# A change to a kernel

A Trainium2 kernel in raw Bass. Each change is traced through the code before it is run; then its result is given, and at the end why.

## The inputs

From the reference program:

~~~python
D_MODEL = 1024
BATCH = 1
SEQ = 512
DEPTH = 2
DEC_BATCH = 8
DEC_SEQ = 4
PAST_LEN = 4096
PAGE_SIZE = 128
N_A_LAYERS = DEPTH // 2
N_B_LAYERS = DEPTH - N_A_LAYERS
GLA_HEADS = 4
GLA_DK = (D_MODEL // 2) // GLA_HEADS
GLA_DV = D_MODEL // GLA_HEADS
GLA_GATE_RANK = 16
GLA_GATE_TEMP = 16.0
GLA_CHUNK = 64
MLA_HEADS = 8
MLA_NOPE = 128
MLA_ROPE = 64
MLA_V = 128
MLA_Q_RANK = 384
MLA_KV_RANK = 256
ROPE_THETA = 10000.0
Q_BLOCK = 128
FFN_DIM = 2816
CONV_W = 3
EPS = 1e-6
kernel_name = 'yoco_gla_mla_convffn_step'
~~~

The reference program's inputs, by name, type and shape:

~~~text
x_prompt: float32 [1, 512, 1024]
x_sample: float32 [8, 4, 1024]
state_gla: float32 [1, 8, 4, 128, 256]
state_ffn_conv: float32 [2, 8, 2, 2816]
cache_ckv: float32 [320, 128, 256]
cache_krope: float32 [320, 128, 64]
page_table: int32 [8, 32]
norm_mix_pre: float32 [2, 1024]
norm_mix_post: float32 [2, 1024]
norm_ffn_pre: float32 [2, 1024]
norm_ffn_post: float32 [2, 1024]
ffn_w_gate: float32 [2, 1024, 2816]
ffn_w_up: float32 [2, 1024, 2816]
ffn_conv_w: float32 [2, 3, 2816]
ffn_conv_b: float32 [2, 2816]
ffn_w_down: float32 [2, 2816, 1024]
gla_w_q: float32 [1, 1024, 512]
gla_w_k: float32 [1, 1024, 512]
gla_w_v: float32 [1, 1024, 1024]
gla_w_gk1: float32 [1, 1024, 16]
gla_w_gk2: float32 [1, 16, 512]
gla_b_gk: float32 [1, 512]
gla_w_r: float32 [1, 1024, 1024]
gla_norm: float32 [1, 256]
gla_w_o: float32 [1, 1024, 1024]
mla_kv_src_norm: float32 [1024]
mla_w_dkv: float32 [1024, 256]
mla_kv_norm: float32 [256]
mla_w_kr: float32 [1024, 64]
mla_w_uk: float32 [256, 8, 128]
mla_w_uv: float32 [256, 8, 128]
mla_w_dq: float32 [1, 1024, 384]
mla_q_norm: float32 [1, 384]
mla_w_uq: float32 [1, 384, 1536]
mla_w_o: float32 [1, 1024, 1024]
~~~

## The kernel

This version passes the check below. Parts that the changes do not touch are left out, as marked.

~~~python
import numpy as np
import concourse.bass as bass
from concourse import mybir
from contextlib import ExitStack
F32 = mybir.dt.float32
F32R = mybir.dt.float32r
U32 = mybir.dt.uint32
I32 = mybir.dt.int32
ALU = mybir.AluOpType
ACT = mybir.ActivationFunctionType
AX = mybir.AxisListType
P = 128
D = 1024
DC = D // P
SEQ, NSEQ, TS = 512, 8, 4
NS = NSEQ * TS
NT = SEQ + NS
HALF = NT // 2
# ... lines 19 to 24 left out
H_M, NOPE, ROPE, VD = 8, 128, 64, 128
QR, KVR = 384, 256
QC, KC = QR // P, KVR // P
FF = 2816
FC = FF // P
PAST, PAGE = 4096, 128
NPG = PAST // PAGE
ROW = KVR + ROPE
# ... lines 33 to 45 left out
P_G1, P_G2, P_F0A, P_F0B, P_M1, P_UQ, P_UK, P_UV, P_M3, P_F1A, P_F1B, P_END = np.cumsum(
    [0, 25, 8, 2 * FC, 16, 6, 4, 2, 2, 8, 2 * FC, 16]).tolist()
T_G1, T_G2, T_F0A, T_F0B, T_M1, T_UQ, T_UK, T_UV, T_M3, T_F1A, T_F1B, T_END = np.cumsum(
    [0, 25, 8, 2 * FC, 8, 6, 12, 8, 8, 8, 2 * FC, 8]).tolist()
SQ_BASE = [0, 8, 16, 24, 32, 40, 42, 45, 53, 61]
SQ_LEN = [8, 8, 8, 8, 8, 2, 3, 8, 8, 8]
class Steps:
    def __init__(self, eng, sem):
        self.eng, self.sem, self.n, self.i, self.per = eng, sem, 0, None, 0
# ... lines 55 to 63 left out
    def leave(self, turns):
        assert self.n == self.n0 + self.per, (self.n - self.n0, self.per)
        self.n = self.n0 + self.per * turns
        self.i = None
def trunk_program(nc, io):
    ctx = ExitStack()
    with ctx:
        def sem(name):
            return ctx.enter_context(nc.semaphore(name))
# ... lines 73 to 90 left out
        ones = keep("ones", [P, P])
        rstd_x = keep("rstd_x", [P, 2, HALF])
        rstd_y = keep("rstd_y", [P, 2, HALF])
        ssq = keep("ssq", [P, 2, HALF])
        scr_off = pos[0]
        sq = keep("sq", [P, 2, NT])
        tb = keep("tb", [P, 2, NT])
        A0 = pos[0]
        xg_h = at("xg_h", A0, [P, DC, NT], F32R)
        xg_l = at("xg_l", A0 + 17408, [P, DC, NT], F32R)
        Z = A0 + 34816
# ... lines 102 to 104 left out
        y_mix = at("y_mix", Z, [P, DC, NT])
# ... lines 106 to 114 left out
        S = at("S", G, [P, H_G, 2, DV])
# ... lines 116 to 130 left out
        a_h = at("a_h", Z, [P, FC, NT], F32R)
        a_l = at("a_l", Z + 47872, [P, FC, NT], F32R)
        y_ffn = at("y_ffn", A0, [P, DC, NT])
# ... lines 134 to 186 left out
        lin = ctx.enter_context(nc.psum_tensor("lin", [P, 4, 512], F32))
        px = ctx.enter_context(nc.psum_tensor("px", [P, 4, 512], F32))
        banks = [lin[:, k, :] for k in range(4)] + [px[:, k, :] for k in range(4)]
        def col(name, k=0, n=1):
            return par[:, PCOL[name] + k:PCOL[name] + k + n]
        raw_ready = [sem("raw_ready0"), sem("raw_ready1")]
        w_hi, w_lo = sem("w_hi"), sem("w_lo")
        w_used = sem("w_used")
        evac = sem("evac")
        mid = sem("mid")
        x_in = [sem(f"x_in{k}") for k in range(4)]
        cst, id_in = sem("cst"), sem("id_in")
        gla_in = sem("gla_in")
        xh_done, xl_done = sem("xh_done"), sem("xl_done")
        sq_done, sq_used = sem("sq_done"), sem("sq_used")
# ... lines 202 to 207 stand in the diff
        flat = lambda ap: ap.rearrange("p a b -> p (a b)")
        z_ps, z_free, sp_a, sp_done, b_done, e_done, dl_done, d_done, qkd = (sem(n) for n in (
            "z_ps", "z_free", "sp_a", "sp_done", "b_done", "e_done", "dl_done", "d_done", "qkd"))
        vt_ps, vt_free, silu_done = sem("vt_ps"), sem("vt_free"), sem("silu_done")
        a_ps, kdt_ps, am_done, kdt_done, ds_ps, int0_ps, o_ps, s_upd = (sem(n) for n in (
            "a_ps", "kdt_ps", "am_done", "kdt_done", "ds_ps", "int0_ps", "o_ps", "s_upd"))
        osq, oln, ors, on_done, ot_ps, og_done, oh_done, ol_done = (sem(n) for n in (
            "osq", "oln", "ors", "on_done", "ot_ps", "og_done", "oh_done", "ol_done"))
        qem_done, kdm_done, dss_ps, ss_upd, gla_out, mz = (sem(n) for n in (
            "qem_done", "kdm_done", "dss_ps", "ss_upd", "gla_out", "mz"))
        st_in, st_out = [sem(f"st_in{k}") for k in range(3)], [sem(f"st_out{k}") for k in range(3)]
        cs_in, us_done, c_done, gelu_done, g2_done, ah_done, al_done, cb_out, v_step, p_step = (sem(n) for n in (
            "cs_in", "us_done", "c_done", "gelu_done", "g2_done", "ah_done", "al_done", "cb_out", "v_step", "p_step"))
        mla_in, wk_in, ck_norm, ckh_done, ckl_done, cqh_done, cql_done, rot_ps, rot_done, kv_out = (sem(n) for n in (
            "mla_in", "wk_in", "ck_norm", "ckh_done", "ckl_done", "cqh_done", "cql_done", "rot_ps", "rot_done", "kv_out"))
        qa_ps, qa_out, qa_done, qr_done, ckn_ps, ckn_done = (sem(n) for n in ("qa_ps", "qa_out", "qa_done", "qr_done", "ckn_ps", "ckn_done"))
        sc_ps, mx_done, pe_done, pn_done, pt_ps, pt_done, pv_ps, mh_done, ml_done = (sem(n) for n in (
            "sc_ps", "mx_done", "pe_done", "pn_done", "pt_ps", "pt_done", "pv_ps", "mh_done", "ml_done"))
        ids_in = sem("ids_in")
        pg_ready = [sem(f"pg_ready{k}") for k in range(len(pages))]
        pg_odd = [sem(f"pg_odd{k}") for k in range(len(pages))]
        t_ps, ta_done, tv_done, tr_done, qk_ps, sm_done, ex_done, scale_done, pts_ps, pts_done, ptn_done, pvg_ps, o_done = (
            sem(n) for n in ("t_ps", "ta_done", "tv_done", "tr_done", "qk_ps", "sm_done", "ex_done", "scale_done", "pts_ps",
# ... lines 231 to 237 left out
        tile_signal = {}
# ... lines 239 to 243 left out
        for t0, t1, p0, per in ((T_UQ, T_UK, P_UQ, 3), (T_UK, T_M3, P_UK, 4)):
# ... lines 245 to 252 left out
        def latent(g, j, lo=0, hi=KVR):
            first = j * ROW + (ROPE if j % 2 else 0)
# ... lines 255 to 278 left out
        def turned(g, part):
            return 5 * (g // 2) + 2 * (g % 2) + part
        def with_new(u):
            return u + 1 + (u + 1) // 2
        BY_PAIR = (2, 4, 8)
        DVE_LAST = (0, 3, 6)
        LAG = 4
        def sums_before(n):
            return sum(k not in BY_PAIR for k in range(n))
# ... lines 288 to 293 stand in the diff
            def load_panel(p, src):
                slot = p % 2
                if p >= 2:
                    sp_.wait_ge(w_lo, p - 1)
                sp_.dma_start(w_raw[:, slot, 0:src.shape[-1]], src).then_inc(raw_ready[slot], 16)
            def load_run(src, p0, s0, count):
                if count % 2:
                    load_panel(p0, src[s0])
                    p0, s0 = p0 + 1, s0 + 1
                with sp_.Fori(0, count // 2) as i:
                    for k in range(2):
                        sp_.wait_ge(w_lo, i * 2 + (p0 + k - 1))
                        sp_.dma_start(w_raw[:, (p0 + k) % 2, 0:src.shape[-1]],
                                      src[i * 2 + (s0 + k)]).then_inc(raw_ready[(p0 + k) % 2], 16)
            sp_.dma_start(par[:], io["par"]).then_inc(cst, 16)
            sp_.dma_start(ones[:], io["consts"][:, 128:256]).then_inc(cst, 16)
# ... lines 310 to 378 left out
            for c_ in range(DC):
                before = sum(k < c_ for k in DVE_LAST)
                if c_ in DVE_LAST:
                    sp_.wait_ge(xv_done, before + 1)
                else:
                    sp_.wait_ge(x_done, 3 * DC + c_ - before + 1)
# ... lines 385 to 389 left out
        def _(pool):
            g = nc.gpsimd
            def split_lo(p):
# ... lines 393 to 396 left out
                g.tensor_tensor(w_l[:, p % 2, 0:n], w_raw[:, p % 2, 0:n], w_h[:, p % 2, 0:n].bitcast(F32), ALU.subtract).then_inc(w_lo, 1)
            def split_lo_at(i, step_, p, chunks):
                pool.wait_ge(w_hi, i * step_ + (p + 1))
                n = P * chunks
                g.tensor_tensor(w_l[:, p % 2, 0:n], w_raw[:, p % 2, 0:n], w_h[:, p % 2, 0:n].bitcast(F32), ALU.subtract).then_inc(w_lo, 1)
# ... lines 402 to 408 stand in the diff
                if layer:
                    pool.wait_ge(cb_out, 16)
                def chunk(i, f):
                    at_f = lambda base_, per: base_ + per * f if i is None else i * per + (base_ + per)
                    ch = f if i is None else i + 1
                    if i is None and f == 0:
                        split_lo(pa + 2)
                    pool.wait_ge(evac, at_f(ta + 1, 2))
                    if i is not None or f or layer:
# ... lines 418 to 467 left out
        def _(act):
            fn = nc.scalar.activation
            def split_hi(p, cols=None):
                if p >= P_END:
                    return
                act.wait_ge(raw_ready[p % 2], 16 * (p // 2 + 1))
                if p >= 2:
                    act.wait_ge(w_used, p - 1)
                n = P * chunks_of(p)
                fn(w_h[:, p % 2, 0:n], w_raw[:, p % 2, 0:n], ACT.Copy).then_inc(w_hi, 1)
            def split_hi_at(i, step, p, chunks):
                act.wait_ge(raw_ready[p % 2], i * (8 * step) + 16 * (p // 2 + 1))
                act.wait_ge(w_used, i * step + (p - 1))
                n = P * chunks
                fn(w_h[:, p % 2, 0:n], w_raw[:, p % 2, 0:n], ACT.Copy).then_inc(w_hi, 1)
            def split_x(out, ch, gain, n):
                fn(out[:, ch, :], x[:, ch, :], ACT.Copy, scale=gain).then_inc(xh_done, 1)
            def square(i, src):
                if i >= 2:
                    act.wait_ge(sq_used, i - 1)
                fn(sq[:, i % 2, :], src, ACT.Square).then_inc(sq_done, 1)
            def log_exp_table():
                nc.scalar.preload_act_table_set("natural_log_exp_and_others")
            def rstd(n, width, out):
                act.wait_ge(sq_used, SQ_BASE[n] + SQ_LEN[n])
# ... lines 493 to 498 stand in the diff
            for ch in range(DC):
                act.wait_ge(x_in[ch // 2], 16)
                split_x(xg_h, ch, col("mix_pre", ch), ch)
                square(ch, x[:, ch, :])
                if ch == LAG:
                    split_hi(1)
            for p in range(P_G2):
                split_hi(p + 2)
                if p == 0:
                    rstd(0, D, rstd_x)
                if p in (1, 3, 5, 7):
# ... lines 510 to 515 left out
                    fn(sp[:], sp[:], ACT.Exp, scale=-1.0).then_inc(sp_a, 1)
                    act.wait_ge(sp_a, 2 * h + 2)
                    fn(sp[:], sp[:], ACT.Ln, bias=ones[:, 0:1]).then_inc(sp_done, 1)
# ... lines 519 to 542 left out
            def output_stat(n):
                w = unit(n)[3]
                act.wait_ge(o_ps, n + 1)
                fn(junk[0:w, :], o_bank[n % 2][0:w, 0:DV], ACT.Square, accum_out=ostat[0:w, 0, n:n + 1]).then_inc(osq, 1)
                act.wait_ge(osq, n + 1)
                fn(ostat[0:w, 1, n:n + 1], ostat[0:w, 0, n:n + 1], ACT.Ln, scale=1.0 / DV, bias=par[0:w, PCOL["eps"]:PCOL["eps"] + 1]).then_inc(oln, 1)
                act.wait_ge(oln, n + 1)
                fn(ostat[0:w, 2, n:n + 1], ostat[0:w, 1, n:n + 1], ACT.Exp, scale=-0.5).then_inc(ors, 1)
            def output_hi(n):
                i, h, tok, w = unit(n)
                act.wait_ge(og_done, 2 * n + 2)
                fn(xg_h[:, 2 * h:2 * h + 2, tok], og[:, n % 2, :, 0:w], ACT.Copy).then_inc(oh_done, 1)
            log_exp_table()
            act.wait_ge(w_used, P_G2)
# ... lines 557 to 559 left out
                    keys_by_token(n + 1)
                if n >= 1:
                    output_stat(n - 1)
                if n >= 2:
                    output_hi(n - 2)
# ... lines 565 to 584 stand in the diff
                split_hi_next = lambda k: split_hi(pa + k)
                def chunk(i, f, steady):
                    if i is None:
                        split_hi(pa + 2 * f + 2)
                    else:
                        split_hi_at(i, 2, pa + 2 + 2, 8)
                    if i is None and f == 0:
                        rstd(n_stat, D, rstd_x)
                        split_hi(pa + 3)
                    act.wait_ge(c_done, 2 * f0 + 2 * f + 2 if i is None else i * 2 + (2 * f0 + 4))
                    if i is not None or f or layer:
                        act.wait_ge(evac, ta + 2 * f if i is None else i * 2 + (ta + 2))
# ... lines 597 to 601 left out
                    act.wait_ge(evac, ta + 2 * f + 2 if i is None else i * 2 + (ta + 4))
                    out = a_h[:, 0, :] if i is None and f == 0 else a_h[:, FC - 1, :] if i is None else a_h[:, i + 1, :]
                    fn(out, a_f[:], ACT.Copy).then_inc(ah_done, 1)
# ... lines 605 to 609 left out
                i0 = SQ_BASE[n_stat + 1]
                with act.Fori(0, DC // 2 - 1) as i:
                    for m in range(2):
                        for k in range(2):
                            split_hi_at(i, 4, pb + 2 * m + k + 2, 11)
                        act.wait_ge(evac, i * 2 + (tb_ + m + 1))
                        act.wait_ge(sq_used, i * 2 + (i0 + m - 1))
                        fn(sq[:, (i0 + m) % 2, :], y_ffn[:, i * 2 + m, :], ACT.Square).then_inc(sq_done, 1)
                for m in range(DC - 2, DC):
# ... lines 619 to 628 stand in the diff
            rstd(4, D, rstd_x)
            split_hi(P_M1 + 2)
            for ch in range(DC):
                split_x(xs_h, ch, col("mix_pre", DC + ch), None)
            split_hi(P_M1 + 3)
            for r in range(KC):
                act.wait_ge(evac, T_M1 + r + 1)
                square(SQ_BASE[5] + r, ckf[:, r, :])
            split_hi(P_M1 + 4)
            split_hi(P_M1 + 5)
            rstd(5, KVR, rstd_y)
            for r in range(KC):
                act.wait_ge(ck_norm, r + 1)
                fn(ck_h[:, r, :], ckf[:, r, 0:SEQ], ACT.Copy).then_inc(ckh_done, 1)
            split_hi(P_M1 + 6)
            for k in range(QC):
                act.wait_ge(evac, T_M1 + 4 + k)
                square(SQ_BASE[6] + k, cq[:, k, :])
                fn(cq_h[:, k, :], cq[:, k, :], ACT.Copy, scale=col("q_norm", k)).then_inc(cqh_done, 1)
# ... lines 648 to 708 left out
            def page_probs_turned(u):
# ... lines 710 to 712 left out
                fn(p_t[:, 0:4, :], p_bank.rearrange("p (k t) -> p k t", k=4), ACT.Copy).then_inc(pts_done, 1)
# ... lines 714 to 723 left out
            split_hi(P_M3)
            page_probs_turned(UNITS - 1)
            split_hi(P_M3 + 1)
            act.wait_ge(fin_v, 3)
            fn(fl[:, 6, :], fl[:, 6, :], ACT.Exp, scale=SCALE).then_inc(fin_a, 1)
            act.wait_ge(fin_ps, NSEQ + 4)
            fn(ps[:, 0:2 * KVR], banks[4][:], ACT.Copy).then_inc(fin_a, 1)
            act.wait_ge(fin_ps, NSEQ + 6)
# ... lines 732 to 739 stand in the diff
        def _(dve):
            v = nc.vector
            step = Steps(dve, v_step)
            def lin2(t, rows=P):
                return lin[0:rows, 2 * (t % 2):2 * (t % 2) + 2, 0:HALF]
            def complete(t):
                s_, n = tile_signal[t]
                dve.wait_ge(s_, n)
            def leave(t, out, scale=None):
                complete(t)
                if scale is None:
                    v.tensor_copy(halves(out), lin2(t)).then_inc(evac, 1)
                else:
                    v.tensor_tensor(halves(out), lin2(t), scale[:], ALU.mult).then_inc(evac, 1)
            def add_square(i, first, n):
                dve.wait_ge(sq_done, i + 1)
                if first:
                    if sums_before(n):
                        dve.wait_ge(stat_ps, sums_before(n))
                    v.tensor_copy(flat(ssq[:]), sq[:, i % 2, :]).then_inc(sq_used, 1)
# ... lines 760 to 769 stand in the diff
                split_x_lo(xg_h, xg_l, ch, col("mix_pre", ch), ch + 1)
                if ch < DC - 1:
                    add_square(ch, ch == 0, 0)
            dve.wait_ge(gla_in, 80)
            def by_chunk(t_):
                return (t_[:, 0:SEQ].rearrange("p (c t) -> p c t", t=CH), t_[:, SEQ:NT].rearrange("p (c t) -> p c t", t=TS))
            def gate(h):
# ... lines 777 to 779 left out
                v.tensor_scalar(halves(zb[:]), px[:, 2:4, 0:HALF], col("b_gk", h), None, ALU.add).then_inc(z_free, 1)
                dve.wait_ge(z_free, h + 1)
                dve.wait_ge(sp_done, h + 1)
                v.scalar_tensor_tensor(out=lg[:], in0=zb[:], scalar=0.0, in1=sp[:], op0=ALU.min, op1=ALU.subtract).then_inc(v_step, step.up())
# ... lines 784 to 786 left out
                v.tensor_tensor_scan(out=bc[:], data0=reset[:], data1=lg[:], initial=0.0, op0=ALU.mult, op1=ALU.add).then_inc(b_done, 1)
# ... lines 788 to 829 left out
            def mask_scores(n):
                i, h, tok, w = unit(n)
# ... lines 832 to 839 left out
            def spread_keys(n):
                i, h, tok, w = unit(n)
# ... lines 842 to 846 left out
            def state_updates(n):
                i, h, tok, w = unit(n)
# ... lines 849 to 874 left out
            def gate_outputs(n):
                i, h, tok, w = unit(n)
# ... lines 877 to 880 left out
            def outputs_lo(n):
                i, h, tok, w = unit(n)
# ... lines 883 to 899 left out
            for h in range(H_G):
# ... lines 901 to 903 left out
                if h + 1 < H_G:
                    spread_keys(17 + h)
                norm_outputs(16 + h)
                sample_updates(h, 1)
# ... lines 908 to 937 stand in the diff
                        i = i0 + ch
                        dve.wait_ge(sq_done, i + 1)
                        v.tensor_tensor(sq[:, i % 2, :], sq[:, (i - 1) % 2, :], sq[:, i % 2, :], ALU.add).then_inc(sq_used, 1)
            def ffn(layer, pa, ta, pb, tb_, n_stat):
                f0 = layer * FC
                v.memset(u[:, 0:2], 0.0).then_inc(v_step, step.up())
                dve.wait_ge(rstd_done, n_stat + 1)
                def conv(f, out, taps, signal_last):
                    w = PCOL["conv_w"] + layer * 3 * FC
                    bcol = PCOL["conv_b"] + layer * FC
                    at_ = (lambda off: par[:, off + f:off + f + 1]) if isinstance(f, int) else (lambda off: par[:, bass.ds(f + off, 1)])
                    v.tensor_scalar(out, taps[2], at_(w + 2 * FC), at_(bcol), ALU.mult, ALU.add).then_inc(v_step, step.up())
                    step.wait()
                    v.scalar_tensor_tensor(out=out, in0=taps[1], scalar=at_(w + FC), in1=out, op0=ALU.mult, op1=ALU.add).then_inc(v_step, step.up())
                    step.wait()
                    v.scalar_tensor_tensor(out=out, in0=taps[0], scalar=at_(w), in1=out, op0=ALU.mult, op1=ALU.add).then_inc(c_done, 1)
                def chunk(i, f):
                    at_f = lambda base_, per: base_ + per * f if i is None else i * per + (base_ + per)
                    chunk_ = f if i is None else i + 1
                    dve.wait_ge(w_used, at_f(pa + 1, 2))
# ... lines 958 to 975 left out
                i0 = SQ_BASE[n_stat + 1]
                def tile(i, m, squares=True):
                    dve.wait_ge(w_used, pb + 2 * m + 2 if i is None else i * 4 + (pb + 2 * m + 2))
                    out = y_ffn[:, m, :] if i is None else y_ffn[:, i * 2 + m, :]
                    v.tensor_copy(halves(out) if i is None else y_ffn[:, i * 2 + m, :].rearrange("p (a b) -> p a b", a=2),
                                  lin2(tb_ + m)).then_inc(evac, 1)
                    if not squares:
                        return
                    dve.wait_ge(sq_done, i0 + m + 1 if i is None else i * 2 + (i0 + m + 1))
                    if i is None and m == 0:
                        dve.wait_ge(stat_ps, sums_before(n_stat + 1))
                        v.tensor_copy(flat(ssq[:]), sq[:, (i0 + m) % 2, :]).then_inc(sq_used, 1)
                    else:
                        dve.wait_ge(sq_used, i0 + m if i is None else i * 2 + (i0 + m))
                        v.tensor_tensor(flat(ssq[:]), flat(ssq[:]), sq[:, (i0 + m) % 2, :], ALU.add).then_inc(sq_used, 1)
                tile(None, 0)
# ... lines 992 to 998 stand in the diff
            def rotate(n, dst):
                dve.wait_ge(rot_ps, n + 1)
                v.tensor_tensor(halves(rot[:, 0, :]), px[:, 2:4, 0:HALF], halves(sin[:]), ALU.mult).then_inc(rot_done, 1)
                v.tensor_tensor(rot[:, 1, :], dst, cos[:], ALU.mult).then_inc(rot_done, 1)
                dve.wait_ge(rot_done, 3 * n + 2)
                v.tensor_tensor(dst, rot[:, 0, :], rot[:, 1, :], ALU.add).then_inc(rot_done, 1)
            dve.wait_ge(rstd_done, 5)
            leave(T_M1, ckf[:, 0, :], rstd_x)
# ... lines 1007 to 1015 left out
            dve.wait_ge(rstd_done, 6)
            for r in range(KC):
                v.scalar_tensor_tensor(out=ckf[:, r, :], in0=ckf[:, r, :], scalar=col("kv_norm", r), in1=flat(rstd_y[:]),
                                       op0=ALU.mult, op1=ALU.mult).then_inc(ck_norm, 1)
# ... lines 1020 to 1049 left out
            def maxima(n):
                h, qb = divmod(n, TILES)
                keys = causal_keys(qb)
                s_ = sc_bank[n % 4]
# ... lines 1054 to 1146 left out
            v.tensor_tensor(fl[:, 6, :], fl[:, 2, :], banks[1][:, 0:NSEQ], ALU.subtract).then_inc(fin_v, 1)
            sums, news = (hl[:, k, :].rearrange("p (b s) -> p b s", s=2) for k in (2, 3))
            v.tensor_tensor(fl[:, 7, :], fl[:, 4, :], sums[:, :, 0], ALU.mult).then_inc(v_step, step.up())
            v.tensor_tensor(fl[:, 5, :], sums[:, :, 1], news[:, :, 1], ALU.add).then_inc(v_step, step.up())
            step.wait()
            v.tensor_tensor(fl[:, 7, :], fl[:, 7, :], fl[:, 5, :], ALU.add).then_inc(fin_v, 1)
            dve.wait_ge(fin_v, 4)
            dve.wait_ge(fin_a, 1)
            v.tensor_tensor(fl[:, 0, :], fl[:, 7, :], fl[:, 6, :], ALU.mult).then_inc(fin_v, 1)
# ... lines 1156 to 1158 left out
            v.tensor_tensor(fl[:, 1, :], fl[:, 1, :], fl[:, 6, :], ALU.mult).then_inc(fin_v, 1)
            dve.wait_ge(fin_v, 7)
            v.tensor_tensor(selw[:], sel[:].unsqueeze(1).to_broadcast([P, NSEQ, NS]), fl[:, 1, :].unsqueeze(2).to_broadcast([P, NSEQ, NS]),
                            ALU.mult).then_inc(fin_v, 1)
            dve.wait_ge(fin_ps, NSEQ + 5)
            for r in range(KC):
                v.tensor_copy(olat[:, r].rearrange("p h (b t) -> p b h t", t=TS),
                              banks[5][:, r * NSEQ * NS:(r + 1) * NSEQ * NS].rearrange("p (b h t) -> p b h t", b=NSEQ, t=TS)).then_inc(fin_v, 1)
# ... lines 1167 to 1173 stand in the diff
            dve.wait_ge(evac, T_END)
            for ch in range(DC + 1):
                if ch < DC:
                    v.scalar_tensor_tensor(out=y_ffn[:, ch, :], in0=y_ffn[:, ch, :], scalar=col("ffn_post", DC + ch), in1=flat(rstd_y[:]),
                                           op0=ALU.mult, op1=ALU.mult).then_inc(t_done, 1)
                if ch - 1 in DVE_LAST:
                    dve.wait_ge(t_done, 3 * DC + ch)
                    v.tensor_tensor(x[:, ch - 1, :], x[:, ch - 1, :], y_ffn[:, ch - 1, :], ALU.add).then_inc(xv_done, 1)
        @block.tensor
        def _(pe):
            mm = nc.tensor.matmul
            def take_panel(p):
                pe.wait_ge(w_lo, p + 1)
            def free_set(t):
                if not isinstance(t, int) or t >= 2:
                    pe.wait_ge(evac, t - 1)
            def tile_matmuls(slot, out_set, x_h, x_l, chunks, w0=0, start=True, stop=True, halves_=(0, 1)):
                n = len(chunks)
                for k, ch in enumerate(chunks):
                    for m, (w, v) in enumerate(((w_h, x_h), (w_h, x_l), (w_l, x_h))):
                        for half in halves_:
                            last = mm(lin[:, 2 * out_set + half, 0:HALF], w[:, slot, (w0 + k) * P:(w0 + k + 1) * P],
                                      v[:, ch, half * HALF:(half + 1) * HALF],
                                      start=start and k == 0 and m == 0, stop=stop and k == n - 1 and m == 2)
                return last
            def panel(p, t, x_h, x_l, arrive=None):
                take_panel(p)
                free_set(t)
# ... lines 1202 to 1218 stand in the diff
                        take_panel(p + 1)
                        free_set(t + 1)
                    if k >= LAG:
                        j = k - LAG
                        last = tile_matmuls((p + 1) % 2, (t + 1) % 2, xg_h, xg_l, (j,), w0=j, start=j == 0, stop=j == DC - 1)
                last.then_inc(w_used, 1)
            def ones_matmuls(src, start, stop):
                for half in range(2):
                    last = mm(px[:, half, 0:HALF], ones[:], src[:, half * HALF:(half + 1) * HALF], start=start, stop=stop)
                return last
            def pair_squares(n, k):
                if k == 1:
                    pe.wait_ge(stat_ln, n)
                pe.wait_ge(sq_used, SQ_BASE[n] + k)
                ones_matmuls(sq[:, (SQ_BASE[n] + k) % 2, :], k == 1, k == SQ_LEN[n] - 1).then_inc(sq_used, 1)
            def stat(n):
                last = SQ_BASE[n] + SQ_LEN[n] - 1
                pe.wait_ge(sq_used, last)
                if n:
                    pe.wait_ge(stat_ln, n)
                ones_matmuls(flat(ssq[:]), True, False).then_inc(stat_ps, 1)
                pe.wait_ge(sq_done, last + 1)
                ones_matmuls(sq[:, last % 2, :], False, True).then_inc(sq_used, 1)
# ... lines 1242 to 1270 left out
            def intra(n):
                i, h, tok, w = unit(n)
# ... lines 1273 to 1281 left out
            def outputs(n):
                i, h, tok, w = unit(n)
# ... lines 1284 to 1330 left out
            def turn(n):
                i, h, tok, w = unit(n)
# ... lines 1333 to 1345 left out
            for h in range(H_G):
                if h + 1 < H_G:
                    intra(17 + h)
                for part in range(2):
                    state_terms(h, part)
                    if h + 1 < H_G:
                        sample_outputs(h + 1, part)
                if h == H_G - 1:
                    take_panel(P_G2)
                    pe.wait_ge(ol_done, 12)
                    pe.wait_ge(ss_upd, NSEQ * H_G - 2)
                    tile_matmuls(P_G2 % 2, T_G2 % 2, xg_h, xg_l, range(DC), halves_=(0,))
                turn(16 + h)
            pe.wait_ge(ol_done, NU)
            pe.wait_ge(og_done, 2 * NU)
# ... lines 1361 to 1379 stand in the diff
                            if k == 0:
# ... lines 1381 to 1389 stand in the diff
                    pe.wait_ge(rot_done, 3 * n)
# ... lines 1391 to 1397 stand in the diff
            pe.wait_ge(mla_in, 16 * 7)
            pe.wait_ge(evac, T_M1 + 3)
            rotate(0, krf)
            panel(P_M1 + 4, T_M1 + 4, xs_h, xs_l)
            panel(P_M1 + 5, T_M1 + 5, xs_h, xs_l)
            stat(6)
            pe.wait_ge(cql_done, QC)
            for k in range(4):
                take_panel(P_UQ + k)
                for j in range(3):
                    t = T_UQ + 3 * k + j
                    free_set(t)
                    tile_matmuls((P_UQ + k) % 2, t % 2, cq_h, cq_l, range(QC), w0=j * QC).then_inc(w_used if j == 2 else mid, 1)
            def rotate_query(n):
                pe.wait_ge(evac, T_UQ + 9 + n)
# ... lines 1413 to 1415 left out
            pe.wait_ge(sq_used, SQ_BASE[7])
            pe.wait_ge(stat_ln, 7)
# ... lines 1418 to 1585 left out
            def first_half(p, t, chunks):
                tile_matmuls(p % 2, t % 2, xg_h, xg_l, chunks, w0=chunks[0], start=chunks[0] == 0, stop=chunks[-1] == DC - 1,
                             halves_=(0,))
# ... lines 1589 to 1614 left out
            for g in range(H_M // 4):
                for r in range(KC):
                    for j in range(4):
                        h = 4 * g + j
                        last = mm(banks[6][32 * j:32 * j + 32, g * VD:(g + 1) * VD], olat[:, r, h, :], wuvr[:, r, h * VD:(h + 1) * VD],
                                  start=r == 0, stop=r == KC - 1, tile_position=(0, 32 * j))
            last.then_inc(fin_ps, 1)
            first_half(P_M3 + 1, T_M3 + 1, range(6, DC))
            pe.wait_ge(fin_a, 3)
            for g in range(H_M // 4):
                last = nc.tensor.transpose(banks[7][:, g * P:(g + 1) * P], ps[:, g * VD:(g + 1) * VD], ident[:])
            last.then_inc(fin_ps, 1)
# ... lines 1627 to 1635 stand in the diff
def panels(w, tiles=1):
    k, m = w.shape
    a = w.reshape(k // P, P, m // P // tiles, tiles, P)
    return np.ascontiguousarray(a.transpose(2, 1, 3, 0, 4)).reshape(m // P // tiles, P, tiles * k)
def by_partition(w):
# ... lines 1641 to 1654 left out
        both = np.stack([panels(a["ffn_w_gate"][layer]), panels(a["ffn_w_up"][layer])], axis=1)
# ... lines 1656 to 1745 left out
~~~

## The check

Each version is built for the chip and then run in the instruction-level simulator with its race detector on. The run must end, and the outputs must be finite and agree with the reference within bounds. A version can fail by a data race, a semaphore race, a deadlock, NaN or inf, wrong values, a read of memory that it has not written, or a refusal by the build. The simulator fills memory that was never written with NaN and refuses most reads of bytes that still belong to an earlier tile.

## Change 1, to the kernel above

~~~diff
--- before.py
+++ after.py
@@ -202,6 +202,8 @@
         stat_ps, stat_ln, rstd_done = sem("stat_ps"), sem("stat_ln"), sem("rstd_done")
         t_done, x_done, xv_done = sem("t_done"), sem("x_done"), sem("xv_done")
         y_out = sem("y_out")
+        h_tile, h_sq, h_sum, h_ln, h_rstd, h_t, h_x, h_hi, h_lo = (sem(n) for n in (
+            "h_tile", "h_sq", "h_sum", "h_ln", "h_rstd", "h_t", "h_x", "h_hi", "h_lo"))
         def chunks_of(p):
             return 11 if P_F0B <= p < P_M1 or p >= P_F1B else 9 if P_UQ <= p < P_UK else 8
         halves = lambda ap: ap.rearrange("p (a b) -> p a b", a=2)
@@ -288,6 +290,11 @@
         sc_bank = (banks[1], banks[7], banks[0], banks[2])
         def causal_keys(qb):
             return (qb + 1) * P
+        HALVED = (1, 3, 7, 9)
+        first, second = slice(0, HALF), slice(HALF, NT)
+        AHEAD = 2
+        def halved(n):
+            return HALVED.index(n) + 1
         block = ctx.enter_context(nc.Block())
         @block.sync
         def _(sp_):
@@ -402,7 +409,8 @@
             def residual(event):
                 for ch in range(1, DC):
                     pool.wait_ge(t_done, DC * event + ch + 1)
-                    g.tensor_tensor(x[:, ch, :], x[:, ch, :], tb[:, ch % 2, :], ALU.add).then_inc(x_done, 1)
+                    tok = second if ch < AHEAD else slice(0, NT)
+                    g.tensor_tensor(x[:, ch, tok], x[:, ch, tok], tb[:, ch % 2, tok], ALU.add).then_inc(x_done, 1)
             def ffn(layer, pa, ta):
                 f0 = layer * FC
                 pool.wait_ge(cs_in, 16 * (layer + 1))
@@ -493,6 +501,27 @@
                 fn(out[:], px[:, 0:2, 0:HALF], ACT.Ln, scale=1.0 / width, bias=col("eps")).then_inc(stat_ln, 1)
                 act.wait_ge(stat_ln, n + 1)
                 fn(out[:], out[:], ACT.Exp, scale=-0.5).then_inc(rstd_done, 1)
+            def last_squares(n, p, t, gain):
+                i = SQ_BASE[n] + SQ_LEN[n] - 1
+                act.wait_ge(sq_used, i - 1)
+                act.wait_ge(h_tile, halved(n))
+                fn(sq[:, i % 2, first], lin[:, 2 * (t % 2), 0:HALF], ACT.Square).then_inc(h_sq, 1)
+                act.wait_ge(h_sum, halved(n))
+                fn(rstd_y[:, 0, :], px[:, 0, 0:HALF], ACT.Ln, scale=1.0 / D, bias=col("eps")).then_inc(h_ln, 1)
+                act.wait_ge(h_ln, halved(n))
+                fn(rstd_y[:, 0, :], rstd_y[:, 0, :], ACT.Exp, scale=-0.5).then_inc(h_rstd, 1)
+                if gain is not None:
+                    for ch in range(AHEAD):
+                        act.wait_ge(h_x, AHEAD * (halved(n) - 1) + ch + 1)
+                        fn(xg_h[:, ch, first], x[:, ch, first], ACT.Copy, scale=col(gain[0], gain[1] + ch)).then_inc(h_hi, 1)
+                s_, done = tile_signal[t]
+                act.wait_ge(s_, done)
+                fn(sq[:, i % 2, second], lin[:, 2 * (t % 2) + 1, 0:HALF], ACT.Square).then_inc(sq_done, 1)
+                split_hi(p)
+                act.wait_ge(sq_used, i + 1)
+                fn(rstd_y[:, 1, :], px[:, 1, 0:HALF], ACT.Ln, scale=1.0 / D, bias=col("eps")).then_inc(stat_ln, 1)
+                act.wait_ge(stat_ln, n + 1)
+                fn(rstd_y[:, 1, :], rstd_y[:, 1, :], ACT.Exp, scale=-0.5).then_inc(rstd_done, 1)
             log_exp_table()
             act.wait_ge(cst, 32)
             split_hi(0)
@@ -565,20 +594,19 @@
             output_stat(NU - 1)
             output_hi(NU - 2)
             output_hi(NU - 1)
-            def output_squares(p0, t0, i0, y):
-                for m in range(DC):
-                    if m < DC - 1:
-                        split_hi(p0 + m + 2)
+            def output_squares(p0, t0, n, gain):
+                for m in range(DC - 1):
+                    split_hi(p0 + m + 2)
                     act.wait_ge(evac, t0 + m + 1)
-                    square(i0 + m, y[:, m, :])
-                split_hi(p0 + DC + 1)
+                    square(SQ_BASE[n] + m, y_mix[:, m, :])
+                last_squares(n, p0 + DC + 1, t0 + DC - 1, gain)
             act.wait_ge(st_out[2], 16)
-            output_squares(P_G2, T_G2, SQ_BASE[1], y_mix)
-            rstd(1, D, rstd_y)
+            output_squares(P_G2, T_G2, 1, ("ffn_pre", 0))
             def next_input(event, out, gain, i0, prior):
                 for ch in range(DC):
                     act.wait_ge(x_done, DC * event + ch + 1)
-                    split_x(out, ch, col(gain[0], gain[1] + ch), None)
+                    tok = second if ch < AHEAD else slice(0, NT)
+                    fn(out[:, ch, tok], x[:, ch, tok], ACT.Copy, scale=col(gain[0], gain[1] + ch)).then_inc(xh_done, 1)
                     square(i0 + ch, x[:, ch, :])
             def ffn(layer, pa, ta, pb, tb_, n_stat):
                 f0 = layer * FC
@@ -619,10 +647,9 @@
                     split_hi(pb + 2 * m + 2)
                     if m < DC - 1:
                         split_hi(pb + 2 * m + 3)
-                    act.wait_ge(evac, tb_ + m + 1)
-                    square(i0 + m, y_ffn[:, m, :])
-                split_hi(pb + 2 * DC + 1)
-                rstd(n_stat + 1, D, rstd_y)
+                        act.wait_ge(evac, tb_ + m + 1)
+                        square(i0 + m, y_ffn[:, m, :])
+                last_squares(n_stat + 1, pb + 2 * DC + 1, tb_ + DC - 1, None if layer else ("kv_src", 0))
             next_input(0, xg_h, ("ffn_pre", 0), SQ_BASE[2], None)
             ffn(0, P_F0A, T_F0A, P_F0B, T_F0B, 2)
             next_input(1, xg_h, ("kv_src", 0), SQ_BASE[4], None)
@@ -732,8 +759,7 @@
             fn(ps[:, 0:2 * VD], banks[6][:, 0:2 * VD], ACT.Copy).then_inc(fin_a, 1)
             act.wait_ge(fin_ps, NSEQ + 7)
             fn(xg_h[:, :, SEQ:NT], banks[7][:, 0:H_M * NS].rearrange("p (h t) -> p h t", h=H_M), ACT.Copy).then_inc(fin_h, 1)
-            output_squares(P_M3, T_M3, SQ_BASE[7], y_mix)
-            rstd(7, D, rstd_y)
+            output_squares(P_M3, T_M3, 7, ("ffn_pre", DC))
             next_input(2, xg_h, ("ffn_pre", DC), SQ_BASE[8], None)
             ffn(1, P_F1A, T_F1A, P_F1B, T_F1B, 8)
         @block.vector
@@ -760,10 +786,11 @@
                 else:
                     dve.wait_ge(sq_used, i)
                     v.tensor_tensor(flat(ssq[:]), flat(ssq[:]), sq[:, i % 2, :], ALU.add).then_inc(sq_used, 1)
-            def split_x_lo(h_, l_, ch, gain, n):
-                dve.wait_ge(xh_done, n)
-                v.scalar_tensor_tensor(out=l_[:, ch, :], in0=x[:, ch, :], scalar=gain, in1=h_[:, ch, :].bitcast(F32),
-                                       op0=ALU.mult, op1=ALU.subtract).then_inc(xl_done, 1)
+            def split_x_lo(h_, l_, ch, gain, n, tok=slice(0, NT)):
+                if n is not None:
+                    dve.wait_ge(xh_done, n)
+                v.scalar_tensor_tensor(out=l_[:, ch, tok], in0=x[:, ch, tok], scalar=gain, in1=h_[:, ch, tok].bitcast(F32),
+                                       op0=ALU.mult, op1=ALU.subtract).then_inc(h_lo if n is None else xl_done, 1)
             dve.wait_ge(cst, 32)
             for ch in range(DC):
                 dve.wait_ge(x_in[ch // 2], 16)
@@ -908,30 +935,46 @@
                 outputs_lo(15 + h)
                 gate_outputs(16 + h)
             outputs_lo(NU - 1)
-            def output_tiles(t0, i0, n, y):
-                for m in range(DC):
-                    leave(t0 + m, y[:, m, :])
-                    if m < DC - 1:
-                        add_square(i0 + m, m == 0, n)
-            output_tiles(T_G2, SQ_BASE[1], 1, y_mix)
             def residual(event, n, t_last, y, gain, ch):
-                if ch == 0:
-                    dve.wait_ge(rstd_done, n + 1)
+                if ch == 1:
                     dve.wait_ge(evac, t_last)
                 if event or ch >= 2:
                     dve.wait_ge(x_done, DC * event + ch - 1)
-                v.scalar_tensor_tensor(out=tb[:, ch % 2, :], in0=y[:, ch, :], scalar=col(gain[0], gain[1] + ch), in1=flat(rstd_y[:]),
-                                       op0=ALU.mult, op1=ALU.mult).then_inc(t_done, 1)
+                tok = second if ch < AHEAD else slice(0, NT)
+                v.scalar_tensor_tensor(out=tb[:, ch % 2, tok], in0=y[:, ch, tok], scalar=col(gain[0], gain[1] + ch),
+                                       in1=flat(rstd_y[:])[:, tok], op0=ALU.mult, op1=ALU.mult).then_inc(t_done, 1)
+            def half_input(n, y, y_gain, gain):
+                dve.wait_ge(h_rstd, halved(n))
+                before = AHEAD * (halved(n) - 1)
+                for ch in range(AHEAD):
+                    v.scalar_tensor_tensor(out=tb[:, ch, first], in0=y[:, ch, first], scalar=col(y_gain[0], y_gain[1] + ch),
+                                           in1=rstd_y[:, 0, :], op0=ALU.mult, op1=ALU.mult).then_inc(h_t, 1)
+                for ch in range(AHEAD):
+                    dve.wait_ge(h_t, before + ch + 1)
+                    v.tensor_tensor(x[:, ch, first], x[:, ch, first], tb[:, ch, first], ALU.add).then_inc(h_x, 1)
+                for ch in range(AHEAD):
+                    dve.wait_ge(h_hi, before + ch + 1)
+                    split_x_lo(xg_h, xg_l, ch, col(gain[0], gain[1] + ch), None, first)
+            def output_tiles(t0, n, y_gain, gain):
+                for m in range(DC):
+                    if m == DC - 1:
+                        half_input(n, y_mix, y_gain, gain)
+                        dve.wait_ge(sq_done, SQ_BASE[n] + DC)
+                    leave(t0 + m, y_mix[:, m, :])
+                    if m < DC - 1:
+                        add_square(SQ_BASE[n] + m, m == 0, n)
             def next_input(event, n, t_last, y, y_gain, split_event, gain, i0):
+                dve.wait_ge(rstd_done, n + 1)
                 residual(event, n, t_last, y, y_gain, 0)
                 dve.wait_ge(t_done, DC * event + 1)
-                v.tensor_tensor(x[:, 0, :], x[:, 0, :], tb[:, 0, :], ALU.add).then_inc(x_done, 1)
+                v.tensor_tensor(x[:, 0, second], x[:, 0, second], tb[:, 0, second], ALU.add).then_inc(x_done, 1)
                 residual(event, n, t_last, y, y_gain, 1)
                 for ch in range(DC):
                     dve.wait_ge(x_done, DC * event + ch + 1)
                     if 0 < ch < DC - 2:
                         residual(event, n, t_last, y, y_gain, ch + 2)
-                    split_x_lo(xg_h, xg_l, ch, col(gain[0], gain[1] + ch), DC * split_event + ch + 1)
+                    split_x_lo(xg_h, xg_l, ch, col(gain[0], gain[1] + ch), DC * split_event + ch + 1,
+                               second if ch < AHEAD else slice(0, NT))
                     if ch == 0:
                         residual(event, n, t_last, y, y_gain, 2)
                     if ch % 2:
@@ -992,7 +1035,11 @@
                 with dve.Fori(0, DC // 2 - 1) as i:
                     for m in (1, 2):
                         tile(i, m)
+                if layer == 0:
+                    half_input(3, y_ffn, ("ffn_post", 0), ("kv_src", 0))
+                dve.wait_ge(sq_done, i0 + DC)
                 tile(None, DC - 1, squares=False)
+            output_tiles(T_G2, 1, ("mix_post", 0), ("ffn_pre", 0))
             next_input(0, 1, T_F0A, y_mix, ("mix_post", 0), 1, ("ffn_pre", 0), SQ_BASE[2])
             ffn(0, P_F0A, T_F0A, P_F0B, T_F0B, 2)
             next_input(1, 3, T_M1, y_ffn, ("ffn_post", 0), 2, ("kv_src", 0), SQ_BASE[4])
@@ -1167,7 +1214,7 @@
             dve.wait_ge(fin_h, 1)
             v.tensor_tensor(xg_l[:, :, SEQ:NT], banks[7][:, 0:H_M * NS].rearrange("p (h t) -> p h t", h=H_M),
                             xg_h[:, :, SEQ:NT].bitcast(F32), ALU.subtract).then_inc(fin_l, 1)
-            output_tiles(T_M3, SQ_BASE[7], 7, y_mix)
+            output_tiles(T_M3, 7, ("mix_post", DC), ("ffn_pre", DC))
             next_input(2, 7, T_F1A, y_mix, ("mix_post", DC), 4, ("ffn_pre", DC), SQ_BASE[8])
             ffn(1, P_F1A, T_F1A, P_F1B, T_F1B, 8)
             dve.wait_ge(rstd_done, 10)
@@ -1202,17 +1249,40 @@
                 if arrive is not None:
                     pe.wait_ge(xl_done, arrive + DC)
                 tile_matmuls(p % 2, t % 2, x_h, x_l, range(DC)).then_inc(w_used, 1)
-            def first_panels(p, t, arrive, n):
+            def last_panel(p, t, n, x_h, x_l, chunks, start):
+                i = SQ_BASE[n] + SQ_LEN[n] - 1
+                tile_matmuls(p % 2, t % 2, x_h, x_l, chunks[:-1], start=start, stop=False, halves_=(0,))
+                pe.wait_ge(sq_used, i)
+                pe.wait_ge(stat_ln, n)
+                ones_matmuls(flat(ssq[:]), True, False).then_inc(stat_ps, 1)
+                tile_matmuls(p % 2, t % 2, x_h, x_l, chunks[-1:], w0=len(chunks) - 1, start=False, halves_=(0,)).then_inc(h_tile, 1)
+                for k, ch in enumerate(chunks):
+                    if k == 2:
+                        pe.wait_ge(h_sq, halved(n))
+                        mm(px[:, 0, 0:HALF], ones[:], sq[:, i % 2, first], start=False, stop=True).then_inc(h_sum, 1)
+                    last = tile_matmuls(p % 2, t % 2, x_h, x_l, (ch,), w0=k, start=start and k == 0, stop=k == len(chunks) - 1,
+                                        halves_=(1,))
+                last.then_inc(w_used, 1)
+                pe.wait_ge(sq_done, i + 1)
+                mm(px[:, 1, 0:HALF], ones[:], sq[:, i % 2, second], start=False, stop=True).then_inc(sq_used, 1)
+            def first_panels(p, t, arrive, n, halves_from=None):
                 take_panel(p)
                 free_set(t)
+                if halves_from is not None:
+                    for k in range(AHEAD):
+                        pe.wait_ge(h_lo, AHEAD * (halved(halves_from) - 1) + k + 1)
+                        tile_matmuls(p % 2, t % 2, xg_h, xg_l, (k,), w0=k, start=k == 0, stop=False, halves_=(0,))
                 for k in range(DC + LAG):
                     if k < DC:
+                        part = dict(w0=k, start=k == 0, stop=k == DC - 1)
+                        if halves_from is not None and k < AHEAD:
+                            part["halves_"] = (1,)
+                        pe.wait_ge(xl_done, arrive + k + 1)
+                        last = tile_matmuls(p % 2, t % 2, xg_h, xg_l, (k,), **part)
+                        if k == DC - 1:
+                            last.then_inc(w_used, 1)
                         if n in BY_PAIR and k % 2:
                             pair_squares(n, k)
-                        pe.wait_ge(xl_done, arrive + k + 1)
-                        last = tile_matmuls(p % 2, t % 2, xg_h, xg_l, (k,), w0=k, start=k == 0, stop=k == DC - 1)
-                        if k == DC - 1:
-                            last.then_inc(w_used, 1)
                     if k == DC and n not in BY_PAIR:
                         stat(n)
                     if k == LAG:
@@ -1361,19 +1431,24 @@
             pe.wait_ge(kdm_done, H_G)
             pe.wait_ge(ss_upd, NSEQ * H_G)
             tile_matmuls(P_G2 % 2, T_G2 % 2, xg_h, xg_l, range(DC), halves_=(1,)).then_inc(w_used, 1)
-            for k in range(1, DC):
+            for k in range(1, DC - 1):
                 panel(P_G2 + k, T_G2 + k, xg_h, xg_l)
-            stat(1)
+            def last_tile(p, t, n):
+                take_panel(p)
+                free_set(t)
+                last_panel(p, t, n, xg_h, xg_l, range(DC), True)
+            last_tile(P_F0A - 1, T_F0A - 1, 1)
             def ffn(layer, pa, ta, pb, tb_, event, n_stat):
                 f0 = layer * FC
-                first_panels(pa, ta, 8 * event, n_stat)
+                first_panels(pa, ta, 8 * event, n_stat, n_stat - 1)
                 with pe.Fori(0, FC - 1) as i:
                     for k in range(2):
                         pe.wait_ge(w_lo, i * 2 + (pa + k + 3))
                         pe.wait_ge(evac, i * 2 + (ta + k + 1))
                         tile_matmuls((pa + k) % 2, (ta + k) % 2, xg_h, xg_l, range(DC)).then_inc(w_used, 1)
                 pe.wait_ge(al_done, f0 + FC // 2)
-                with pe.Fori(0, DC // 2) as i:
+                down = lambda k: range(k * FC // 2, (k + 1) * FC // 2)
+                with pe.Fori(0, DC // 2 - 1) as i:
                     for m in range(2):
                         for k in range(2):
                             pe.wait_ge(w_lo, i * 4 + (pb + 2 * m + k + 1))
@@ -1381,9 +1456,15 @@
                                 pe.wait_ge(evac, i * 2 + (tb_ + m - 1))
                             else:
                                 pe.wait_ge(al_done, f0 + FC)
-                            tile_matmuls((pb + k) % 2, (tb_ + m) % 2, a_h, a_l, range(11 * k, 11 * k + 11),
-                                         start=k == 0, stop=k == 1).then_inc(w_used, 1)
-                stat(n_stat + 1)
+                            tile_matmuls((pb + k) % 2, (tb_ + m) % 2, a_h, a_l, down(k), start=k == 0, stop=k == 1).then_inc(w_used, 1)
+                for m in range(DC - 2, DC):
+                    for k in range(2):
+                        take_panel(pb + 2 * m + k)
+                        if k == 0:
+                            free_set(tb_ + m)
+                        if m < DC - 1 or k == 0:
+                            tile_matmuls((pb + k) % 2, (tb_ + m) % 2, a_h, a_l, down(k), start=k == 0, stop=k == 1).then_inc(w_used, 1)
+                last_panel(pb + 2 * DC - 1, tb_ + DC - 1, n_stat + 1, a_h, a_l, down(1), False)
             ffn(0, P_F0A, T_F0A, P_F0B, T_F0B, 1, 2)
             def rotate(n, src):
                 if n:
@@ -1391,7 +1472,7 @@
                 for half in range(2):
                     last = mm(px[:, 2 + half, 0:HALF], swap[:], src[:, half * HALF:(half + 1) * HALF], start=True, stop=True)
                 last.then_inc(rot_ps, 1)
-            first_panels(P_M1, T_M1, 16, 4)
+            first_panels(P_M1, T_M1, 16, 4, 3)
             panel(P_M1 + 2, T_M1 + 2, xg_h, xg_l)
             panel(P_M1 + 3, T_M1 + 3, xs_h, xs_l, arrive=24)
             stat(5)
@@ -1627,9 +1708,9 @@
             pe.wait_ge(fin_l, 1)
             for k in range(2):
                 tile_matmuls((P_M3 + k) % 2, (T_M3 + k) % 2, xg_h, xg_l, range(DC), halves_=(1,)).then_inc(w_used, 1)
-            for k in range(2, DC):
+            for k in range(2, DC - 1):
                 panel(P_M3 + k, T_M3 + k, xg_h, xg_l)
-            stat(7)
+            last_tile(P_F1A - 1, T_F1A - 1, 7)
             ffn(1, P_F1A, T_F1A, P_F1B, T_F1B, 4, 8)
 _OUTS = [("y_t", (P, DC, NT)), ("gla_p", (P, H_G, DV)), ("gla_s", (H_G, P, NSEQ, DV)),
          ("conv_out", (DEPTH, P, FC, 2 + 2 * NSEQ)), ("ckv", (P, KC, NT)), ("krope", (ROPE, NT))]
~~~

### Trace

1. Hunks in order.
 - Nine semaphores `h_tile` … `h_lo`; constants `HALVED`, `first`, `second`, `AHEAD`, `halved`.
 - Pool `residual`: channel 1 adds only the second half.
 - ACT `last_squares`; it replaces the last square and `rstd` for n = 1, 3, 7, 9. It reads `lin` directly and writes `rstd_y` by halves and `xg_h[:, 0:2, first]`. ACT `next_input` narrows channels 0 and 1 to `second`.
 - DVE `split_x_lo` gets `tok`; `half_input` writes `tb`, `x`, `xg_l` first halves; `output_tiles` moves; the `evac` wait goes from ch 0 to ch 1.
 - PE `last_panel`, early half matmuls in `first_panels`, `pair_squares` after the matmul, down loop cut to 3 trips plus a static tail.

2. Constants. P_G2=25, P_F0A=33, P_F0B=77, P_M1=93, P_M3=107, P_F1A=115, P_F1B=159, P_END=175. T_G2=25, T_F0A=33, T_F0B=77, T_M1=85, T_M3=119, T_F1A=127, T_F1B=171. HALF=272. `halved` gives 1, 2, 3, 4. `P_F0A - 1` = 32 = P_G2+7 and `P_F1A - 1` = 114 = P_M3+7, as the panel loops require.

3. PE order for n=1, i=15. Seven chunks of half 0 go to bank 2*(t%2), stop=False. `sq_used >= 15` and `stat_ln >= 1` follow, then `ssq` goes to `px` banks 0 and 1 with start=True. Chunk 7 of half 0 increments `h_tile`. Half 1 chunks 0 and 1 run, `h_sq >= 1` is awaited, and `sq` first adds to `px` bank 0. The rest of half 1 increments `w_used` to 33. After `sq_done >= 16`, bank 1 closes and `sq_used` becomes 16. Weight offsets are 0..6, then `w0=7`, then `w0=k`; start is true only at k=0 of each half. Each bank has one group and one start, so no `first_mm` clears another group's bits, the danger the Trainium skill's PSUM page describes.

4. Can this cycle? ACT needs `evac >= 32` for its m=6 square, supplied by DVE's tile 31. DVE's m=6 `add_square` needs `sq_done >= 15`, supplied by that ACT square, and raises `sq_used` to 15. ACT then needs `sq_used >= 14`, raised by DVE, and `h_tile`, `h_sum`: PE steps behind satisfied waits. ACT waits `h_x`; DVE reaches `half_input` before tile 32's evacuation and needs only `h_rstd`. ACT's second square needs the tile signal for panel 32, which PE raises without needing `h_x`. `split_hi(34)` needs `w_used >= 33`, already raised. PE's `sq_done >= 16` comes from ACT. No cycle.

5. PSUM conflicts. ACT reads lin bank 2*(t%2) while PE writes the adjoining bank; DVE was on the other set for tile t-1. DVE evacuates tile t only after `dve.wait_ge(sq_done, SQ_BASE[n] + DC)`, so both ACT reads are over. ACT reads `px` 0 after `h_sum`; PE's next write there waits for the next `stat_ln`, raised by a later ACT instruction.

6. Does early `xg_h[:, ch, first]` overwrite something the last panel still reads? For n=1 and 7 PE is reading `v[:, ch, 272:544]` only; all half-0 reads precede `h_tile`. The second half is rewritten in `next_input` after ACT's `act.wait_ge(s_, done)`. DVE writes `xg_l` first after `h_hi`, also behind `h_tile`.

7. For n=3 `y_ffn` and `xg_h` share A0, 17408 bytes each, with equal channel offsets. ACT's write to channel 0 waits `h_x >= 3`; both DVE reads of `y_ffn[:, 0:2, first]` into `tb` come before that add. ACT squared those channels itself, and DVE awaited those squares through `sq_done` before it raised `h_x`. The second halves stay intact, and `residual` reads just `y[:, ch, second]`. `xg_l` begins past `y_ffn`. The operand in flight is `a_h` at Z, disjoint.

8. `tb` reuse. For event 1 `half_input` writes `tb[:, 0:2, first]`; Pool's last readers were event 0 channels 6 and 7. DVE awaited `x_done >= 8` at ch=7 of `next_input(0)`. For event 2, 16 covers Pool's readers of event 1. Later, `residual(ch=2)` writes the whole slot 0: the first-half reader incremented `h_x`, ACT awaited it and raised `h_hi`, which DVE awaited; the second-half reader is covered by `x_done >= 8*event+1`.

9. Same-engine read after write on DVE. `tb` is guarded by `h_t` (1,2; 3,4; 5,6), `x` by `h_hi`. `y[:, 0:2]` was evacuated long before, and ACT's `evac` waits precede `h_rstd`. In `residual` ch 0 the lost `evac` wait matters little: `rstd_done` comes after ACT saw those tiles; from ch 1 the wait stands, so `y[:, 7]` is settled.

10. Counts. Per event: `xh_done` 8, `xl_done` 8, `x_done` 8, `t_done` 8, with the half work on `h_*`. Per n: one each of `stat_ps`, `stat_ln`, `rstd_done`, and `sq_done`/`sq_used` advance by 8. `h_lo` reaches 2, 4, 6, matching `halves_from` 1, 3, 7. n=9 has `gain` None and no DVE `half_input`, consistent on both sides.

11. Down projection. The Fori covers m=0..5; the tail gives m=6 panels pb+12, pb+13, m=7 k=0 panel pb+14 with start=True and stop=False, then `last_panel` with chunks 11..21, start=False. ACT splits pb+15 at m=6, pb+16 at m=7 after `w_used >= pb+15`, pb+17 inside `last_squares` after `w_used >= pb+16`. DVE tiles run 0, then 1..6, then 7. These agree; for layer 1 `split_hi` returns at P_END.

12. `first_panels`. t=33: `evac >= 32` is met before `half_input`, so PE can run half 0 of k=0,1 early. In the loop, k=0,1 take half 1 only, with start at k=0; k≥2 takes both. Could `pair_squares` after the matmul stall? ACT's square 18 needs `sq_used >= 17` (DVE), square 19 needs 18 (PE's pair at k=1), and PE gets there after `xl_done` for k=1 only. Matmul k=3 needs ACT's split of channel 3, which precedes square 19. No cycle, and bank start at k==1 still follows `stat_ln`.

13. `sq` slots. ACT's first-half write to slot i%2 follows `sq_used >= i-1`. The next user, i+2, waits `i+1`, raised by PE's bank 1 matmul, after its bank 0 read. `rstd_y` first half is overwritten at n=3 and 7 long after DVE's readers, through `sq_used` and `evac`.

14. Unseen: lines 239 to 243 and 245 to 252 fill `tile_signal`, now also looked up for T_F0B+7 and T_F1B+7; the printed DVE down tile waits on `w_used` by hand instead, so membership is not shown. Whether an omitted line rebinds `first` inside an engine body is also not shown. Neither is guessed at.

15. Weighing. No printed line yields a race, cycle or wrong operand. The riskiest access is ACT's write of `xg_h[:, 0:2, first]` over live `y_ffn` at n=3 and over the operand at n=1; `act.wait_ge(h_x, ...)` and `act.wait_ge(h_tile, halved(n))` close it. The forecast is that the version passes.

Verdict before the run: it passes the check (chance of passing: 82 in 100).

### Result

The version passed the check.

## Why change 1 passed

A near version failed with a data race:

~~~text
PsumBankConflict: PSUM bank conflict (core 0): DVE READ(lin) and the earlier Activation READ(lin) both use PSUM bank 1, partitions 0-31, and nothing orders them: the earlier instruction is Activation instruction #208 and engine DVE is only synchronized with Activation instructions through #207.
Prior Instruction I-5256 : ACT Activation wait:S[w_used]>=33 out=[dt.float32@sq_59_set+816:[[1088, 128], [1, 272]]] in=[dt.float32@lin_set+512:[[2048, 128], [1, 272]], 0, 1, 0] func=ActivationFunctionType.Square  update:S[sq_done]++1
[cut]
~~~

From that version to this one (the hunks that bear on the fault; 11 others are left out):

~~~diff
--- before.py
+++ after.py
@@ -939,19 +941,24 @@
                 if event or ch >= 2:
                     dve.wait_ge(x_done, DC * event + ch - 1)
-                v.scalar_tensor_tensor(out=tb[:, ch % 2, :], in0=y[:, ch, :], scalar=col(gain[0], gain[1] + ch), in1=flat(rstd_y[:]),
-                                       op0=ALU.mult, op1=ALU.mult).then_inc(t_done, 1)
+                tok = second if ch < AHEAD else slice(0, NT)
+                v.scalar_tensor_tensor(out=tb[:, ch % 2, tok], in0=y[:, ch, tok], scalar=col(gain[0], gain[1] + ch),
+                                       in1=flat(rstd_y[:])[:, tok], op0=ALU.mult, op1=ALU.mult).then_inc(t_done, 1)
             def half_input(n, y, y_gain, gain):
                 dve.wait_ge(h_rstd, halved(n))
-                v.scalar_tensor_tensor(out=tb[:, 0, first], in0=y[:, 0, first], scalar=col(*y_gain), in1=rstd_y[:, 0, :],
-                                       op0=ALU.mult, op1=ALU.mult).then_inc(h_t, 1)
-                dve.wait_ge(h_t, halved(n))
-                v.tensor_tensor(x[:, 0, first], x[:, 0, first], tb[:, 0, first], ALU.add).then_inc(h_x, 1)
-                dve.wait_ge(h_hi, halved(n))
-                v.scalar_tensor_tensor(out=xg_l[:, 0, first], in0=x[:, 0, first], scalar=col(*gain),
-                                       in1=xg_h[:, 0, first].bitcast(F32), op0=ALU.mult, op1=ALU.subtract).then_inc(h_lo, 1)
+                before = AHEAD * (halved(n) - 1)
+                for ch in range(AHEAD):
+                    v.scalar_tensor_tensor(out=tb[:, ch, first], in0=y[:, ch, first], scalar=col(y_gain[0], y_gain[1] + ch),
+                                           in1=rstd_y[:, 0, :], op0=ALU.mult, op1=ALU.mult).then_inc(h_t, 1)
+                for ch in range(AHEAD):
+                    dve.wait_ge(h_t, before + ch + 1)
+                    v.tensor_tensor(x[:, ch, first], x[:, ch, first], tb[:, ch, first], ALU.add).then_inc(h_x, 1)
+                for ch in range(AHEAD):
+                    dve.wait_ge(h_hi, before + ch + 1)
+                    split_x_lo(xg_h, xg_l, ch, col(gain[0], gain[1] + ch), None, first)
             def output_tiles(t0, n, y_gain, gain):
                 for m in range(DC):
                     if m == DC - 1:
                         half_input(n, y_mix, y_gain, gain)
+                        dve.wait_ge(sq_done, SQ_BASE[n] + DC)
                     leave(t0 + m, y_mix[:, m, :])
                     if m < DC - 1:
@@ -1036,4 +1038,5 @@
                 if layer == 0:
                     half_input(3, y_ffn, ("ffn_post", 0), ("kv_src", 0))
+                dve.wait_ge(sq_done, i0 + DC)
                 tile(None, DC - 1, squares=False)
             output_tiles(T_G2, 1, ("mix_post", 0), ("ffn_pre", 0))
~~~

The tightest place is the end of a halved tile. ACT now squares the second half straight from PSUM: `fn(sq[:, i % 2, second], lin[:, 2 * (t % 2) + 1, 0:HALF], ACT.Square).then_inc(sq_done, 1)`. DVE evacuates the same tile, and `complete(t)` in `leave` waits only for PE. What orders the two readers is `dve.wait_ge(sq_done, SQ_BASE[n] + DC)` before `leave`, and `dve.wait_ge(sq_done, i0 + DC)` before the last down tile.

The near version lacks both waits. Its message fits n = 1: the wait is `w_used` >= 33, and the output starts at sq+816 = 544 + 272, the second half of slot 15 % 2. The input is lin+512, bank 1, the second bank of even tile 32. The DVE reader is likely that tile's evacuation. DVE was ordered through #207, likely the `xg_h` copy awaited by `h_hi`; the square is #208. Now DVE waits for `sq_done` 16, raised by that square.

The deciding rule is in the message and the Trainium skill's PSUM page: two engines may not access one bank and quadrant together, reads included. Before the change ACT squared `y_mix` or `y_ffn` after `evac`, so only DVE read those banks. A near fault at n = 3 is not run.

On a chip. No chip run of this version is shown, and a pass in the simulator leaves that open.

The trace in hindsight. The forecast was right. Step 5 decided it: it found that DVE evacuates "only after `dve.wait_ge(sq_done, SQ_BASE[n] + DC)`", the wait whose absence failed the near version. It quotes only the `output_tiles` form; n = 3 and n = 9 rely on `dve.wait_ge(sq_done, i0 + DC)`, with i0 + DC = 32 and 69. Step 15 ranks the `xg_h` write as riskiest, which the waits it names do close; the near version broke at step 5's place.



Step 14 rested on left-out lines. The result settles both doubts for the simulator: `tile_signal` has usable entries for the last down tiles, and no hidden rebinding of `first` breaks the slices.

To carry over. When a change makes a second engine read a PSUM tile directly beside the engine that evacuates it, check that one reader waits for the other's completion at every such tile; a wait by both on the matmul does not order two reads of one bank.
